# A change to a kernel

A Trainium2 kernel in Tile for eight cores. Each change is traced through the code before it is run; then its result is given, and at the end why.

## The inputs

From the reference program:

~~~python
D_MODEL = 1024
BATCH = 1
SEQ = 256
DEPTH = 2
CTX_LEN = 256
GRID_W = 64
N_EVEN = (DEPTH + 1) // 2
N_ODD = DEPTH // 2
RMS_EPS = 1e-6
ADA_STD = 0.5 * D_MODEL ** -0.5
A_HEADS = 4
A_DK = 128
A_DV = 128
A_CHUNK = 64
A_WIDTH = A_HEADS * A_DV
B_GROUPS = 4
B_CH = 128
B_CHUNK = 128
B_WIDTH = B_GROUPS * B_CH
MIX_WIDTH = A_WIDTH + B_WIDTH
EVEN_IN = 3 * A_HEADS * A_DK + 2 * A_WIDTH + 2 * B_WIDTH
C_HEADS = 8
C_NOPE = 128
C_ROPE = 64
C_V = 128
C_QRANK = 384
C_KVRANK = 256
C_IN = C_QRANK + C_KVRANK + C_ROPE
Q_BLOCK = 128
ROPE_THETA = 10000.0
ATTN_SCALE = (C_NOPE + C_ROPE) ** -0.5
M_GROUPS = 4
M_PER_GROUP = 8
M_EXPERTS = M_GROUPS * M_PER_GROUP
M_TOPK = 2
M_FF = 512
M_ROWS = 256
kernel_name = 'hybrid_hgrn2_gmlp_mla_hmoe_dit'
_drawn_inputs = setup_float32
def setup_float32(seed: int = 0) -> dict:
    key = jax.random.key(0)
    ks = iter(jax.random.split(key, 32))
    nrm = lambda shape, s: jax.random.normal(next(ks), shape, jnp.float32) * s
    gain = lambda shape: 1.0 + nrm(shape, 0.01)
    D = D_MODEL
    return {
        'x': nrm((BATCH, SEQ, D), 1.0),
        'c': nrm((BATCH, D), 1.0),
        'ctx': nrm((BATCH, CTX_LEN, D), 1.0),
        'c_ctx': nrm((D,), 1.0),
        'ada_w': nrm((DEPTH, D, 6 * D), ADA_STD),
        'ada_b': nrm((DEPTH, 6 * D), 0.01),
        'norm_mix_g': gain((DEPTH, D)),
        'norm_ffn_g': gain((DEPTH, D)),
        'ev_w_in': nrm((N_EVEN, D, EVEN_IN), D ** -0.5),
        'ev_lb_logits': nrm((N_EVEN + 1, A_HEADS * A_DK), 0.1),
        'ev_onorm_g': gain((N_EVEN, A_DV)),
        'ev_sgu_g': gain((N_EVEN, B_WIDTH)),
        'ev_w_s': nrm((N_EVEN, B_GROUPS, B_CHUNK, B_CHUNK), B_CHUNK ** -0.5),
        'ev_b_s': 1.0 + nrm((N_EVEN, B_GROUPS, B_CHUNK), 0.01),
        'ev_w_out': nrm((N_EVEN, MIX_WIDTH, D), MIX_WIDTH ** -0.5),
        'od_w_in': nrm((N_ODD, D, C_IN), D ** -0.5),
        'od_q_norm_g': gain((N_ODD, C_QRANK)),
        'od_w_uq': nrm((N_ODD, C_QRANK, C_HEADS * (C_NOPE + C_ROPE)), C_QRANK ** -0.5),
        'od_kv_norm_g': gain((N_ODD, C_KVRANK)),
        'od_w_ukv': nrm((N_ODD, C_KVRANK, C_HEADS * (C_NOPE + C_V)), C_KVRANK ** -0.5),
        'od_w_out': nrm((N_ODD, C_HEADS * C_V, D), (C_HEADS * C_V) ** -0.5),
        'moe_w_r1': nrm((DEPTH, D, M_GROUPS), D ** -0.5),
        'moe_b_r1': nrm((DEPTH, M_GROUPS), 0.01),
        'moe_w_r2': nrm((DEPTH, M_GROUPS, D, M_PER_GROUP), D ** -0.5),
        'moe_b_r2': nrm((DEPTH, M_GROUPS, M_PER_GROUP), 0.01),
        'moe_w_gu': nrm((DEPTH, M_EXPERTS, D, 2 * M_FF), D ** -0.5),
        'moe_w_dn': nrm((DEPTH, M_EXPERTS, M_FF, D), M_FF ** -0.5),
        'final_g': gain((D,)),
    }
def setup_float32(seed=0):
    import zlib
    import numpy as np
    out = dict(_drawn_inputs(seed))
    spreads = {}
    factors = {'ctx': 2.858,
     'ada_b': 3.233,
     'norm_mix_g': 6.736,
     'norm_ffn_g': 5.628,
     'ev_lb_logits': 3.142,
     'ev_onorm_g': 8.0,
     'ev_sgu_g': 8.0,
     'ev_b_s': 8.0,
     'od_q_norm_g': 22.312,
     'od_kv_norm_g': 37.821,
     'moe_b_r1': 7.78,
     'moe_b_r2': 8.0,
     'final_g': 38.539}
    for name, (base, spread) in spreads.items():
        noise = np.random.default_rng([zlib.crc32(name.encode()), seed]).standard_normal(out[name].shape)
        drawn = base * np.exp(spread * noise) if base else spread * noise
        out[name] = __import__('jax').numpy.asarray(drawn.astype(out[name].dtype))
    for name, factor in factors.items():
        out[name] = (out[name] * factor).astype(out[name].dtype)
    return out
def setup_inputs():
    return {k: jnp.asarray(v).astype(jnp.bfloat16) for k, v in setup_float32(0).items()}
~~~

## The kernel

This version passes the check below. Parts that the changes do not touch are left out, as marked.

~~~python
import concourse.tile as tile, concourse.bass as bass
from concourse import mybir
import numpy as np
import ml_dtypes
dt = mybir.dt
A = mybir.AluOpType
F = mybir.ActivationFunctionType
f32, bf = dt.float32, dt.bfloat16
AX = mybir.AxisListType
DBG = None
E8 = ("core_a", "core_b", "hbm")
RG = [list(range(8))]
EPS = 1e-6
def input_shard_spec():
    return {
        "ada_w": (None, None, E8),
        "ada_b": (None, E8),
        "moe_w_gu": (None, E8, None, None),
        "moe_w_dn": (None, E8, None, None),
    }
def _const_tables():
    eye = np.eye(128, dtype=np.float32)
# ... lines 23 to 29 left out
    iota = np.tile(np.arange(1, 65, dtype=np.float32)[None], (128, 1))
# ... lines 31 to 49 left out
    for p in range(8):
# ... lines 51 to 53 left out
        if st == 0:
            core[p, :64, 4:68] = cos[:, 64 * q:64 * q + 64]
            core[p, :64, 68:132] = sin[:, 64 * q:64 * q + 64]
        else:
            core[p, :64, 4:68] = 1
    return big.astype(ml_dtypes.bfloat16), rope, core
def kernel(tc, ins, outs):
    nc = tc.nc
    V, S, G, T, D = nc.vector, nc.scalar, nc.gpsimd, nc.tensor, nc.sync
    def dbg(n, ap):
        if DBG is None:
            return
        d = nc.dram_tensor("dbg_" + n, list(ap.shape), ap.dtype)
        DBG[n] = "dbg_" + n
        D.dma_start(out=d[:], in_=ap)
    pid = nc.partition_id()
    head = pid // 2
    st = pid % 2
    blk = pid // 4
    half = (pid // 2) % 2
    from contextlib import ExitStack
    es = ExitStack()
    with es:
        sb = es.enter_context(tc.tile_pool(name="sb", bufs=1))
        ps = es.enter_context(tc.tile_pool(name="ps", bufs=8, space=bass.MemoryType.PSUM))
        wpool = es.enter_context(tc.tile_pool(name="wp", bufs=4))
        def P(name, shape=(128, 512), dtype=f32):
            return ps.tile(list(shape), dtype, name=name, tag="b")
        def heat(n, w=512):
            hp = P("heat")
            for _ in range(n):
                T.matmul(hp[:, 0:w], identb, bigb[:, 0:w], start=True, stop=True)
        def bcast(dst, src, pattern, **kw):
            with tc.collective(replica_groups=RG, shared_outs=[dst[:]], sems=1) as cc:
                (recv,) = cc.sems
                inc = cc.remote_dma_broadcast_einops(dst[:], src[:], remote_sem=recv, **{kw.get("k", "repeat"): pattern})
                cc.wait_inc(recv, inc, acquire=[dst[:]])
        tb, trope, tcore = _const_tables()
        NB = tb.shape[1]
        bigb = sb.tile([128, NB], bf, name="bigb")
        big = sb.tile([128, NB], f32, name="big")
        corec = sb.tile([128, 132], f32, name="corec")
        vecA = sb.tile([28, 128], bf, name="vecA")
        vecB = sb.tile([50, 128], bf, name="vecB")
        ident = big[:, 0:128]
        mfwd = big[:, 128:256]
        mrev = big[:, 256:384]
        identb = bigb[:, 0:128]
        upperb = bigb[:, 384:512]
        iota = big[:, 512:576]
        m8 = big[:, 576:592].rearrange("p (a b) -> p a b", a=2)
        hmask = big[:, 592:594]
        vt = sb.tile([128, 94], f32, name="vt")
        cm = sb.tile([128, 8, 4], bf, name="cm")
        fx = corec[:, 0:1]
        xT = sb.tile([128, 8, 64], f32, name="xT")
        wro = [sb.tile([128, 8, 36], bf, name=f"wro{l}") for l in range(2)]
        rbias = [sb.tile([64, 36], bf, name=f"rbias{l}") for l in range(2)]
        modall = [sb.tile([128, 48, 2], f32, name=f"modall{l}") for l in range(2)]
        modown = [sb.tile([128, 48], f32, name=f"modown{l}") for l in range(2)]
        e0 = ExitStack()
        s0w = e0.enter_context(tc.tile_pool(name="s0", bufs=1))
        eA = ExitStack()
        sA = eA.enter_context(tc.tile_pool(name="sA", bufs=1))
        xt = sA.tile([128, 2, 1024], bf, name="xt")
        xo = s0w.tile([64, 1024], bf, name="xo")
        adaw = [sA.tile([128, 8, 768], bf, name="adaw0"), None]
        def ld_split(dst, src, nsp, eng=None):
            K = dst.shape[1]
            w = K // nsp
            for i in range(nsp):
                (eng or D).dma_start(out=dst[:, i * w:(i + 1) * w], in_=src[:, i * w:(i + 1) * w])
        def gate(t, ev, n):
            st_ = t.shape[1] // n
            G.tensor_copy(t[0:1, 0:t.shape[1]:st_, 0:1].rearrange("p a b -> p (a b)"), ev[0:1, 0:n])
        D.dma_start(out=vecA[0:8, :], in_=ins["c"][0].rearrange("(k p) -> k p", p=128))
        S.dma_start(out=vecA[8:16, :], in_=ins["c_ctx"][:].rearrange("(k p) -> k p", p=128))
        S.dma_start(out=vecA[16:28, :], in_=ins["ada_b"][:, :].rearrange("l (k p) -> (l k) p", p=128))
        S.dma_start(out=corec[:], in_=nc.inline_tensor(tcore, name="tcore")[bass.ds(pid, 1)].rearrange("a p f -> p (a f)"))
        D.dma_start(out=bigb[:], in_=nc.inline_tensor(tb, name="tb")[:])
        adaw_src = ins["ada_w"][0].rearrange("(k p) n -> p k n", p=128)
        D.dma_start(out=adaw[0][:, 0:4], in_=adaw_src[:, 0:4])
        D.dma_start(out=adaw[0][:, 4:8], in_=adaw_src[:, 4:8])
        with tc.If(st < 1) as cmp:
            D.dma_start(out=xt[:], in_=ins["x"][0].rearrange("(t p) d -> p t d", p=128))
        with cmp.Else():
            D.dma_start(out=xt[:], in_=ins["ctx"][0].rearrange("(t p) d -> p t d", p=128))
        ones = sb.tile([128, 128], f32, name="ones")
        G.memset(ones[:], 1.0)
        warm = sb.tile([1, 2], f32, name="warm")
        S.activation(warm[:], ones[0:1, 0:2], F.Tanh)
        mhalf = sb.tile([128, 4], f32, name="mhalf")
        G.memset(mhalf[:], -0.5)
        S.dma_start(out=vecB[34:50, :], in_=ins["norm_mix_g"][:, :].rearrange("l (k p) -> (l k) p", p=128))
        S.dma_start(out=vecB[24:26, :], in_=ins["ev_lb_logits"][:, bass.ds(head * 128, 128)])
        S.dma_start(out=vecB[31:32, :], in_=ins["ev_onorm_g"][:, :])
        S.dma_start(out=vecB[32:34, :], in_=ins["ev_sgu_g"][0][bass.ds(half * 256, 256)].rearrange("(k p) -> k p", p=128))
        S.dma_start(out=vecB[0:16, :], in_=ins["norm_ffn_g"][:, :].rearrange("l (k p) -> (l k) p", p=128))
        S.dma_start(out=vecB[16:24, :], in_=ins["final_g"][:].rearrange("(k p) -> k p", p=128))
        S.dma_start(out=vecB[26:29, :], in_=ins["od_q_norm_g"][0].rearrange("(k p) -> k p", p=128))
        S.dma_start(out=vecB[29:31, :], in_=ins["od_kv_norm_g"][0].rearrange("(k p) -> k p", p=128))
        hx = sb.tile([64, 2], f32, name="hx")
        G.memset(hx[:, 0:1], 0.5)
        G.tensor_scalar(hx[:, 1:2], corec[0:64, 0:1], 0.5, None, A.mult)
        onesb = sb.tile([128, 128], bf, name="onesb")
        G.memset(onesb[:], 1.0)
        rmask = []
        for i, zc in enumerate((0, 63)):
            rm = s0w.tile([128, 4, 64], f32, name=f"rmask{i}")
            G.memset(rm[:], 1.0)
            G.memset(rm[:, :, zc:zc + 1], 0.0)
            rmask.append(rm[:].rearrange("p a b -> p (a b)"))
        V.tensor_copy(big[:], bigb[:])
        win = ins["ev_w_in"][0]
        def wld(dst, off, n):
            D.dma_start(out=dst, in_=win[:, bass.ds(off, n)].rearrange("(k p) n -> p k n", p=128))
        wf1 = s0w.tile([128, 8, 128], bf, name="wf1")
        wf2 = s0w.tile([128, 8, 128], bf, name="wf2")
        wig = s0w.tile([128, 8, 256], bf, name="wig")
        wq = s0w.tile([128, 8, 128], bf, name="wq")
        wv = s0w.tile([128, 8, 512], bf, name="wv")
        wu = s0w.tile([128, 8, 256], bf, name="wu")
        wld(wf1[:], head * 128 + 512, 128)
        wld(wf2[:], head * 128 + 1024, 128)
        pv = P("pv", (128, 28), bf)
        T.transpose(pv[:], vecA[:], identb[:28, :28])
        V.tensor_copy(vt[:, 0:28], pv[:])
        cs = s0w.tile([128, 16], f32, name="cs")
        S.activation(cs[:], vt[:, 0:16], F.Tanh, scale=0.5)
        V.scalar_tensor_tensor(cs[:], cs[:], 1.0, vt[:, 0:16], A.add, A.mult)
        V.tensor_scalar(cs[:], cs[:], 0.5, None, A.mult)
        csv = cs[:].rearrange("p (s k) -> p k s", s=2)
        V.tensor_copy(cm[:, :, 0:2], csv)
        V.tensor_tensor(cm[:, :, 2:4], csv, cm[:, :, 0:2], A.subtract)
        ss = s0w.tile([128, 2], f32, name="ss")
        junk = sA.tile([128, 1024], bf, name="junk")
        junk2 = sA.tile([128, 1024], bf, name="junk2")
        S.activation(junk[:], xt[:, 0, :], F.Square, accum_out=ss[:, 0:1])
        V.scalar_tensor_tensor(junk2[:], xt[:, 1, :], 1.0, xt[:, 1, :], A.mult, A.mult, accum_out=ss[:, 1:2])
        rs = s0w.tile([128, 2], f32, name="rs")
        V.tensor_scalar(rs[:], ss[:], 1.0 / 1024, EPS, A.mult, A.add)
        G.tensor_tensor(rs[:], rs[:], mhalf[:, 0:2], A.pow)
        dgh = sA.tile([128, 2, 128], bf, name="dgh")
        dgl = sA.tile([128, 2, 128], bf, name="dgl")
        for t in range(2):
            V.tensor_scalar(dgh[:, t, :], ident, rs[:, t:t + 1], None, A.mult)
            V.scalar_tensor_tensor(dgl[:, t, :], ident, rs[:, t:t + 1], dgh[:, t, :], A.mult, A.subtract)
        def adaln(l):
            pa = P(f"pa{l}", (128, 6, 4))
            for p in range(6):
                for k in range(8):
                    T.matmul(pa[:, p, :], adaw[l][:, k, p * 128:(p + 1) * 128], cm[:, k, :], start=(k == 0), stop=(k == 7))
            ml = sb.tile([128, 6, 2], f32, name=f"ml{l}")
            V.tensor_tensor(ml[:], pa[:, :, 0:2], vt[:, 16 + 6 * l:22 + 6 * l].unsqueeze(2).broadcast_to([128, 6, 2]), A.add)
            V.tensor_tensor(ml[:], pa[:, :, 2:4], ml[:], A.add)
            return ml
        def adaln_ex(l, ml):
            ma = modall[l]
            with tc.collective(replica_groups=RG, shared_outs=[ma[:]], sems=1) as cc:
                (recv,) = cc.sems
                inc = cc.remote_dma_broadcast_einops(ma[:].rearrange("p (r k) s -> p r (k s)", r=8), ml[:].rearrange("p k s -> p (k s)"), remote_sem=recv, repeat="R p f -> S p R f")
                cc.wait_inc(recv, inc, acquire=[ma[:]])
            V.tensor_copy(modown[l][:], ma[:, :, bass.ds(st, 1)].rearrange("p a b -> p (a b)"))
        heat(6)
        ml0 = adaln(0)
        adaln_ex(0, ml0)
        def gate2(ap):
            G.tensor_copy(ap, ml0[0:1, 0:ap.shape[-1], 0])
        wsr = s0w.tile([128, 2, 128], bf, name="wsr")
        bsb = s0w.tile([128, 2, 128], bf, name="bsb")
# ... lines 224 to 229 left out
        gate2(xo[0:1, 0:1])
        wld(wig[:, :, 0:128], head * 128 + 1536, 128)
        wld(wig[:, :, 128:256], head * 128 + 2048, 128)
        wld(wq[:], head * 128, 128)
        wld(wv[:, :, 0:256], half * 256 + 3072, 256)
        wld(wv[:, :, 256:512], (half * -256) + 3328, 256)
        wld(wu[:], half * 256 + 2560, 256)
        D.dma_start(out=wsr[:], in_=ins["ev_w_s"][0][bass.ds(half * 2, 2)].rearrange("g t s -> t g s"))
        D.dma_start(out=bsb[:], in_=ins["ev_b_s"][0][bass.ds(half * 2, 2)].rearrange("(o g) t -> o g t", o=1).broadcast_to([128, 2, 128]))
        with tc.If(st < 1) as cmp:
            D.dma_start(out=xo[:], in_=ins["x"][0][bass.ds(head * 64, 64), :])
        with cmp.Else():
            D.dma_start(out=xo[:], in_=ins["ctx"][0][bass.ds(head * 64, 64), :])
        wo = sb.tile([128, 8, 1024], bf, name="wo", tag="wo")
        gate(wo, modown[0], 4)
        ld_split(wo, ins["ev_w_out"][0].rearrange("(k p) n -> p k n", p=128), 4)
        def ld_router(l):
            D.dma_start(out=wro[l][:, :, 0:4], in_=ins["moe_w_r1"][l].rearrange("(k p) n -> p k n", p=128))
            for g in range(4):
                D.dma_start(out=wro[l][:, :, 4 + 8 * g:12 + 8 * g], in_=ins["moe_w_r2"][l][g].rearrange("(k p) n -> p k n", p=128))
            D.dma_start(out=rbias[l][:, 0:4], in_=ins["moe_b_r1"][l:l + 1, :].broadcast_to([64, 4]))
            D.dma_start(out=rbias[l][:, 4:36], in_=ins["moe_b_r2"][l:l + 1].rearrange("o g e -> o (g e)").broadcast_to([64, 32]))
        G.tensor_copy(wro[0][0:1, 0, 0:36:4], modown[0][0:1, 0:9])
        ld_router(0)
        moew = {}
        scrA = wpool.tile([128, 4096], f32, name="scrA", tag="gu")
        scrB = wpool.tile([128, 4, 2, 256], f32, name="scrB", tag="dn")
        def load_exp(l, e, ev=None):
            g_ = wpool.tile([128, 8, 1024], bf, name=f"gu{l}{e}", tag="gu")
            d_ = wpool.tile([128, 4, 1024], bf, name=f"dn{l}{e}", tag="dn")
            if ev is not None:
                gate(g_, ev, 4)
                gate(d_, ev, 2)
            ld_split(g_, ins["moe_w_gu"][l, e].rearrange("(k p) n -> p k n", p=128), 4)
            ld_split(d_, ins["moe_w_dn"][l, e].rearrange("(k p) n -> p k n", p=128), 2)
            moew[l, e] = (g_, d_)
        load_exp(0, 0, modown[0])
        pvB = P("pvB", (128, 50), bf)
        T.transpose(pvB[:], vecB[:], identb[:50, :50])
        V.tensor_copy(vt[:, 44:94], pvB[:])
        gs0 = s0w.tile([128, 8], f32, name="gs0")
        V.scalar_tensor_tensor(gs0[:], modown[0][:, 8:16], 1.0, vt[:, 78:86], A.add, A.mult)
        hTh = s0w.tile([128, 8, 256], bf, name="hTh")
        hTl = s0w.tile([128, 8, 256], bf, name="hTl")
        htmp = [sA.tile([128, 2, 256], f32, name=f"htmp{i}") for i in range(4)]
        for kp in range(4):
            ph = P(f"ph{kp}", (128, 2, 256))
            for kk_ in range(2):
                k = 2 * kp + kk_
                for t in range(2):
                    o_ = ph[:, kk_, t * 128:(t + 1) * 128]
                    T.matmul(o_, xt[:, t, k * 128:(k + 1) * 128], dgh[:, t, :], start=True, stop=False)
                    T.matmul(o_, xt[:, t, k * 128:(k + 1) * 128], dgl[:, t, :], start=False, stop=True)
            ht = htmp[kp]
            for kk_ in range(2):
                k = 2 * kp + kk_
                S.activation(hTh[:, k, :], ph[:, kk_, :], F.Identity, bias=modown[0][:, k:k + 1], scale=gs0[:, k:k + 1])
                if kp == 2:
                    S.activation(ht[:, kk_, :], ph[:, kk_, :], F.Identity, bias=modown[0][:, k:k + 1], scale=gs0[:, k:k + 1])
                    continue
                V.tensor_scalar(ht[:, kk_, :], ph[:, kk_, :], gs0[:, k:k + 1], modown[0][:, k:k + 1], A.mult, A.add)
            (G if kp < 2 else V).tensor_tensor(hTl[:, 2 * kp:2 * kp + 2, :], ht[:], hTh[:, 2 * kp:2 * kp + 2, :], A.subtract)
        hT = (hTh, hTl)
        hb = [s0w.tile([128, 8, 128], bf, name=f"hb{i}") for i in range(2)]
        eA.close()
        eB = ExitStack()
        s0 = eB.enter_context(tc.tile_pool(name="sB", bufs=1, reuse_waits="tile"))
        def acc(out, lhs, rhs, K, hl=2, k0=0):
            n = K * hl
            i = 0
            for z in range(hl):
                for k in range(k0, k0 + K):
                    T.matmul(out, lhs(k, z), rhs(k, z), start=(i == 0), stop=(i == n - 1))
                    i += 1
        pf = P("pf", (128, 2, 256))
        for i, w in enumerate((wf1, wf2)):
            acc(pf[:, i, :], lambda k, z: w[:, k, :], lambda k, z: hT[z][:, k, :], 8)
        th, lf, kk, bb = (scrB[:, i_] for i_ in range(4))
        S.activation(th, pf[:], F.Tanh, scale=0.5)
        lbv = s0.tile([128, 4], f32, name="lbv")
        V.tensor_tensor(lbv[:, 0:1], vt[:, 68:69], vt[:, 69:70], A.subtract)
        S.activation(lbv[:, 1:2], lbv[:, 0:1], F.Tanh, scale=0.5)
        V.tensor_scalar(lbv[:, 2:3], lbv[:, 1:2], -0.25, 0.25, A.mult, A.add)
        V.tensor_scalar(lbv[:, 3:4], lbv[:, 1:2], 0.25, 0.75, A.mult, A.add)
        B1, A1 = lbv[:, 2:3], lbv[:, 3:4]
        nB1 = s0.tile([128, 1], f32, name="nB1")
        V.tensor_scalar(nB1[:], B1, -1.0, None, A.mult)
        onh = s0.tile([128, 1], f32, name="onh")
        V.tensor_scalar(onh[:], vt[:, 75:76], 0.5, None, A.mult)
        vv = s0.tile([128, 2, 128], f32, name="vv")
        sg = s0.tile([128, 2, 128], f32, name="sg")
        tg = s0.tile([128, 2, 128], f32, name="tg")
        pi = P("pi", (128, 2, 256))
        for t in range(2):
            acc(pi[:, t, :], lambda k, z: hT[z][:, k, t * 128:128 + t * 128], lambda k, z: wig[:, k, :], 8)
        S.activation(tg[:], pi[:, :, 128:256], F.Tanh, scale=0.5)
        S.copy(vv[:], pi[:, :, 0:128])
        V.scalar_tensor_tensor(sg[:], tg[:], 1.0, pi[:, :, 128:256], A.add, A.mult)
        pq = P("pq", (128, 256))
        acc(pq[:], lambda k, z: wq[:, k, :], lambda k, z: hT[z][:, k, :], 8)
        V.tensor_copy(hb[0][:], hTh[:, :, bass.ds(blk * 128, 128)])
        V.tensor_copy(hb[1][:], hTl[:, :, bass.ds(blk * 128, 128)])
        pvv = P("pvv")
        acc(pvv[:], lambda k, z: hb[z][:, k, :], lambda k, z: wv[:, k, :], 8)
        pu = P("pu", (128, 2, 128))
        for g in range(2):
            acc(pu[:, g, :], lambda k, z: wu[:, k, g * 128:(g + 1) * 128], lambda k, z: hb[z][:, k, :], 8)
        S.activation(lf, th, F.Ln, bias=A1, scale=B1)
        V.tensor_scalar(kk, th, nB1[:], B1, A.mult, A.add)
        V.tensor_tensor_scan(bb[:, 0, :], rmask[0], lf[:, 0, :], 0.0, A.mult, A.add)
        V.tensor_tensor_scan(bb[:, 1, ::-1], rmask[1][:, ::-1], lf[:, 1, ::-1], 0.0, A.mult, A.add)
        enb = s0.tile([128, 2, 256], f32, name="enb")
        eb = s0.tile([128, 2, 256], f32, name="eb")
        for i in range(2):
            S.activation(enb[:, i, :], bb[:, i, :], F.Exp, scale=-1.0)
            S.activation(eb[:, i, :], bb[:, i, :], F.Exp)
        qT = s0.tile([128, 2, 2, 64], f32, name="qT")
        S.copy(qT[:].rearrange("p t c x -> p (t c x)"), pq[:])
        gv = s0.tile([128, 512], f32, name="gv")
        S.activation(gv[:], pvv[:], F.Gelu_apprx_tanh)
        uT = s0.tile([128, 2, 128], f32, name="uT")
        S.activation(uT[:], pu[:], F.Gelu_apprx_tanh)
        OF = ((0, 64, 63, 0), (64, 0, 0, 1))
        kd, qc, DD, ktT = [], [], [], []
        ptt = P("ptt", (128, 2, 2, 128))
        for i in range(2):
# ... lines 356 to 358 left out
            kd_ = s0.tile([128, 2, 2, 64], f32, name=f"kd{i}")
            V.tensor_tensor(kd_[:].rearrange("p t c x -> p (t c x)"), kk[:, i, :], enb[:, i, :], A.mult)
            d_ = s0.tile([128, 2, 2], f32, name=f"dd{i}")
            V.tensor_copy(d_[:, :, s_:s_ + 1], eb4[:, :, s_, dl:dl + 1])
            V.tensor_tensor(d_[:, :, f_:f_ + 1], eb4[:, :, f_, dl:dl + 1], eb4[:, :, s_, dl:dl + 1], A.mult)
            kl = s0.tile([128, 2, 2, 64], f32, name=f"kl{i}")
# ... lines 365 to 367 left out
            kT_ = s0.tile([128, 2, 128], f32, name=f"ktT{i}")
            S.copy(kT_[:], ptt[:, i])
            ktT.append(kT_)
            kd.append(kd_[:].rearrange("p t c x -> p (t c x)"))
            DD.append([d_[:, t, f_:f_ + 1] for t in range(2)])
        pS = [P(f"pS{i}", (128, 2, 128)) for i in range(2)]
        Sst = s0.tile([128, 2, 128], f32, name="Sst")
        dsc = s0.tile([128, 2, 128], f32, name="dsc")
        for i in range(2):
# ... lines 377 to 380 left out
            V.tensor_tensor(Sst[:, i, :], Sst[:, i, :], pS[i][:, 1 - t1, :], A.add)
            S.copy(dsc[:, i, :], pS[i][:, t1, :])
        snd = s0.tile([128, 4, 2, 2, 64], bf, name="snd")
        hrv = s0.tile([128, 8, 128], bf, name="hrv")
        Srv = scrA[:, 0:2048].rearrange("p (r f) -> p r f", r=8)
        grv = scrA[:, 2048:4096].bitcast(bf).rearrange("p (r f) -> p r f", r=8)
        mixT = s0.tile([128, 8, 2, 64], bf, name="mixT")
        with tc.collective(replica_groups=RG, shared_outs=[Srv, grv, hrv[:]], sems=3) as cc:
# ... lines 389 to 391 left out
            for i in range(2):
                o1, o2, dl, t1 = OF[i]
                cA, cB, cC = (0, 1, 2) if i == 0 else (2, 1, 0)
                f_, s_ = o1 // 64, o2 // 64
                eb4 = eb[:, i, :].rearrange("p (t c x) -> p t c x", t=2, c=2)
                q_ = s0.tile([128, 2, 3, 64], f32, name=f"qc{i}")
# ... lines 398 to 402 left out
            for i in range(2):
                o1, o2, dl, t1 = OF[i]
                cA, cB, cC = (0, 1, 2) if i == 0 else (2, 1, 0)
                msk = mfwd if i == 0 else mrev
                psc = P(f"psc{i}", (128, 2, 192))
                for t in range(2):
                    T.matmul(psc[:, t, :], kd[i][:, t * 128:(t + 1) * 128], qc[i][:, t].rearrange("p c x -> p (c x)"), start=True, stop=True)
                sT = s0.tile([128, 2, 128], f32, name=f"sT{i}")
# ... lines 411 to 420 left out
            bst = s0.tile([128, 6], f32, name="bst")
            bag = s0.tile([128, 2], f32, name="bag")
            V.bn_stats(bst[:], gv[:])
            V.bn_aggr(bag[:], bst[:])
            lrs = s0.tile([128, 1], f32, name="lrs")
            V.tensor_scalar(lrs[:], bag[:, 1:2], EPS, None, A.add)
            G.tensor_tensor(lrs[:], lrs[:], mhalf[:, 0:1], A.pow)
            vn = s0.tile([128, 256], f32, name="vn")
# ... lines 429 to 432 left out
            wsT = s0.tile([128, 2, 128], f32, name="wsT")
# ... lines 434 to 437 left out
            gm = s0.tile([128, 2, 128], f32, name="gm")
# ... lines 439 to 441 left out
            gmz = s0.tile([128, 2, 2, 128], bf, name="gmz")
            S.copy(gmz[:, 0], gm[:])
            V.tensor_tensor(gmz[:, 1], gm[:], gmz[:, 0], A.subtract)
            incG = cc.remote_dma_broadcast_einops(grv, gmz[:].rearrange("p z g t -> p (z g t)"), remote_sem=semG, repeat="R p f -> S p R f")
            cc.wait_inc(semG, incG, acquire=[grv])
            S0 = s0.tile([128, 2, 128], f32, name="S0")
            V.tensor_scalar(S0[:].rearrange("p i v -> p (i v)"), Srv.rearrange("p (h s) f -> p h s f", s=2)[:, bass.ds(head, 1), 1, :].rearrange("p h f -> p (h f)"), fx, None, A.mult)
            S1 = s0.tile([128, 2, 128], f32, name="S1")
            for i in range(2):
                t1 = OF[i][3]
                V.scalar_tensor_tensor(S1[:, i, :], S0[:, i, :], DD[i][t1], dsc[:, i, :], A.mult, A.add)
            for t in range(2):
                for i in range(2):
                    qi = qc[i][:, t, 1:3] if i == 0 else qc[i][:, t, 0:2]
                    T.matmul(po[t][:], qi.rearrange("p c x -> p (c x)"), (S0 if t == OF[i][3] else S1)[:, i, :], start=False, stop=(i == 1))
            oss = s0.tile([128, 2], f32, name="oss")
            og = s0.tile([128, 2, 128], f32, name="og")
# ... lines 459 to 467 left out
            for s_ in range(2):
                S.activation(snd[:, :, s_, 0, :], pot[:], F.Copy, scale=onh[:])
            for s_ in range(2):
                V.scalar_tensor_tensor(snd[:, :, s_, 1, :], pot[:], onh[:], snd[:, :, s_, 0, :], A.mult, A.subtract)
            incH = cc.remote_dma_broadcast_einops(hrv[:], snd[:].rearrange("p q s c t -> p (q s) (c t)"), remote_sem=semH, rearrange="R p S f -> S p R f")
            cc.wait_inc(semH, incH, acquire=[hrv[:]])
        e_x = sb.tile([128, 8, 64], f32, name="tmpx")
        def resid(xv, pyv, l, g, sl=slice(0, 8)):
            n_ = sl.stop - sl.start
            gate_ = modown[l][:, g * 8 + sl.start:g * 8 + sl.stop].unsqueeze(2).broadcast_to([128, n_, 64])
            V.tensor_tensor(e_x[:, sl], pyv, gate_, A.mult)
            V.tensor_tensor(xv[:, sl], xv[:, sl], e_x[:, sl], A.add)
        pxt = P("pxt", (128, 8, 64), bf)
        for k in range(8):
            T.transpose(pxt[:, k, :], xo[:, k * 128:(k + 1) * 128], identb[:64, :64])
        S.copy(xT[:], pxt[:])
        g6 = grv.rearrange("p (a b s) (z g t) -> p a b s z g t", a=2, b=2, z=2, g=2)
        for b in range(2):
            for g in range(2):
                V.tensor_copy(mixT[:, 4 + 2 * b + g], g6[:, bass.ds(blk, 1), b, bass.ds(st, 1), :, g, bass.ds(half * 64, 64)].rearrange("p a s z t -> p (a s z) t"))
        pyg = P("pyg", (128, 8, 64))
        for d in range(8):
            acc(pyg[:, d, :], lambda k, z: wo[:, k, d * 128:(d + 1) * 128], lambda k, z: mixT[:, k, z, :], 4, 2, 4)
        S.copy(mixT[:, 0:4, :, :].rearrange("p h z t -> p h (z t)"), hrv[:].rearrange("p (h s) f -> p h s f", s=2)[:, :, bass.ds(st, 1), :].rearrange("p h s f -> p h (s f)"))
        resid(xT, pyg[:], 0, 2)
        py = P("py", (128, 8, 64))
# ... lines 494 to 500 left out
        el = es.enter_context(tc.tile_pool(name="late", bufs=1, reuse_waits="tile"))
        wuq = el.tile([128, 3, 256], bf, name="wuq")
        wukv = el.tile([128, 2, 256], bf, name="wukv")
        rope = el.tile([64, 512], f32, name="rope")
        sq = sb.tile([128, 8, 64], f32, name="sq")
        hh = sb.tile([128, 8, 64], f32, name="hh")
        hhl = sb.tile([128, 2, 8, 64], bf, name="hhl")
        stv = sb.tile([64, 2], f32, name="stv")
        dgs = sb.tile([64, 2, 64], f32, name="dgs")
# ... lines 510 to 524 left out
        def normmod(l, vcol, si, nm):
            gsx = sb.tile([128, 8], f32, name="gsx" + nm)
            V.scalar_tensor_tensor(gsx[:], modown[l][:, (si + 1) * 8:(si + 2) * 8], 1.0, vt[:, vcol:vcol + 8], A.add, A.mult)
            rp = colstat(xT[:], [(0, 8, 1024)], nm)
            V.tensor_tensor(hh[:], xT[:], gsx[:].unsqueeze(2).broadcast_to([128, 8, 64]), A.mult)
            V.tensor_tensor(hh[:], hh[:], rp[:, 0, :].unsqueeze(1).broadcast_to([128, 8, 64]), A.mult)
            V.tensor_tensor(hh[:], hh[:], modown[l][:, si * 8:(si + 1) * 8].unsqueeze(2).broadcast_to([128, 8, 64]), A.add)
            S.copy(hhl[:, 0], hh[:])
            V.tensor_tensor(hhl[:, 1], hh[:], hhl[:, 0], A.subtract)
        iotab = sb.tile([128, 64], bf, name="iotab")
        V.tensor_copy(iotab[:], iota)
        def moe(l, after_w=None, after_combine=None):
            em = ExitStack()
            m = em.enter_context(tc.tile_pool(name=f"moe{l}", bufs=1, reuse_waits="tile"))
            HL = 2 if l == 0 else 1
            normmod(l, 44 + 8 * l, 3, f"f{l}")
            dbg(f"h2_{l}", hh[:])
            NP = 4
            ydt = f32 if l == 0 else bf
            yb = [m.tile([128, 8, 128], ydt, name=f"yb{i}") for i in range(NP)]
            for i in range(NP):
                G.memset(yb[i][:], 0.0)
            ht = [m.tile([64, 1024], bf, name=f"ht{z}", tag=f"ht{z}") for z in range(HL)]
            hall = [m.tile([128, 4, 1024], bf, name=f"hall{z}", tag=f"hall{z}") for z in range(HL)]
            wall = m.tile([128, 4, 32], f32, name="wall")
            W = m.tile([64, 32], f32, name="W")
            with tc.collective(replica_groups=RG, shared_outs=[h_[:] for h_ in hall] + [wall[:]], sems=HL + 1) as cc:
                def bc16(dst, src, sem):
                    inc = 0
                    for a in range(4):
                        inc += cc.remote_dma_broadcast_einops(dst[:, a, :], src[a * 16:(a + 1) * 16, :], remote_sem=sem, repeat="R p c -> S (R p) c")
                    cc.wait_inc(sem, inc, acquire=[dst[:]])
# ... lines 557 to 559 left out
                for z in range(HL):
# ... lines 561 to 563 left out
                    pts.append(pt)
                    (S.copy if z == 0 else V.tensor_copy)(ht[z][:], pt[:])
                bc16(hall[0], ht[0], cc.sems[0])
                L = m.tile([64, 36], f32, name="L")
                V.tensor_tensor(L[:], pl[:], rbias[l][:], A.add)
                sc = m.tile([64, 8], f32, name="sc")
                V.tensor_reduce(sc[:, 0:1], L[:, 0:4], axis=AX.X, op=A.max)
                gmk = m.tile([64, 4], f32, name="gmk")
                V.tensor_scalar(gmk[:], L[:, 0:4], sc[:, 0:1], -1e30, A.is_lt, A.mult)
                Lm = m.tile([64, 4, 8], f32, name="Lm")
                V.tensor_tensor(Lm[:], L[:, 4:36].rearrange("p (g e) -> p g e", g=4), gmk[:].unsqueeze(2).broadcast_to([64, 4, 8]), A.add)
                Lf = Lm[:].rearrange("p g e -> p (g e)")
                t8 = m.tile([64, 8], f32, name="t8")
                V.max(t8[:], Lf)
                V.tensor_scalar(sc[:, 3:4], t8[:, 0:1], -1.0, None, A.mult)
                ex = m.tile([64, 32], f32, name="ex")
                S.activation(ex[:], Lf, F.Exp, bias=sc[:, 3:4])
                V.tensor_scalar(sc[:, 1:2], sc[:, 0:1], -1.0, None, A.mult)
                e4 = m.tile([64, 4], f32, name="e4")
                S.activation(e4[:], L[:, 0:4], F.Exp, bias=sc[:, 1:2], accum_out=sc[:, 2:3])
                V.scalar_tensor_tensor(W[:], Lf, t8[:, 1:2], ex[:], A.is_ge, A.mult, accum_out=sc[:, 4:5])
                V.tensor_tensor(sc[:, 5:6], sc[:, 4:5], sc[:, 2:3], A.mult)
                V.reciprocal(sc[:, 6:7], sc[:, 5:6])
                V.tensor_scalar(W[:], W[:], sc[:, 6:7], hx[:, l:l + 1], A.mult, A.mult)
                dbg(f"W{l}", W[:])
                bc16(wall, W, cc.sems[HL])
                if HL == 2:
                    bc16(hall[1], ht[1], cc.sems[1])
            if after_w is not None:
                after_w(wall[:, 0, :])
            mk = m.tile([128, 4, 4], bf, name="mk")
            V.tensor_scalar(mk[:], wall[:, :, bass.ds(pid * 4, 4)], 0.0, None, A.is_gt)
            mkf = mk[:].rearrange("p a e -> p (a e)")
            pp = P(f"pp{l}", (128, 20))
# ... lines 598 to 600 left out
            pos = m.tile([128, 4, 4], f32, name="pos")
            V.tensor_tensor(pos[:].rearrange("p a e -> p (a e)"), pp[:, 0:16], mkf, A.mult)
            posb = m.tile([128, 4, 4], bf, name="posb")
            oh = m.tile([128, 4, 4, 64], bf, name="oh")
            def onehot():
                V.tensor_copy(posb[:], pos[:])
                for a in range(4):
                    V.tensor_tensor(oh[:, a], posb[:, a].unsqueeze(2).broadcast_to([128, 4, 64]), iotab[:].unsqueeze(1).broadcast_to([128, 4, 64]), A.is_equal)
            onehot()
            wl = m.tile([128, 4, 4], f32, name="wl")
            V.tensor_copy(wl[:], wall[:, :, bass.ds(pid * 4, 4)])
            whl = m.tile([128, 4, 8], bf, name="whl")
            V.tensor_copy(whl[:, :, 0:4], wl[:])
# ... lines 614 to 617 left out
            cmx = m.tile([1, 1], f32, name="cmx")
            V.tensor_reduce(cmx[:], pcn[0:1, :], axis=AX.X, op=A.max)
            cmi = m.tile([1, 1], dt.int32, name="cmi")
            V.tensor_copy(cmi[:], cmx[:])
            xg = m.tile([128, HL, 8, 256], bf, name="xg")
            at = [m.tile([128, HL, 4, 64], bf, name=f"at{e}") for e in range(4)]
            tgs = [m.tile([128, 4, 64], f32, name=f"tgm{i}", tag=f"tgm{i}") for i in range(2)]
            def experts(ohT, at, nm):
                pw = P(f"pw{nm}", (128, 2, 8))
                ws = m.tile([128, 2], f32, name="ws" + nm)
                wst = m.tile([128, 2, 8], f32, name="wst" + nm)
                for z in range(HL):
                    for dp in range(4):
                        pg = P(f"pg{nm}{z}{dp}", (128, 2, 256))
                        for d2 in range(2):
                            d = 2 * dp + d2
                            for a in range(4):
                                T.matmul(pg[:, d2, :], hall[z][:, a, d * 128:(d + 1) * 128], oh[:, a].rearrange("p e j -> p (e j)"), start=(a == 0), stop=(a == 3))
                        (S.copy if dp % 2 == 0 else V.tensor_copy)(xg[:, z, 2 * dp:2 * dp + 2, :], pg[:])
                for pr in range(2):
                    pt = P(f"poh{nm}{pr}", (128, 4, 128), bf)
# ... lines 639 to 645 left out
                for e in range(4):
# ... lines 647 to 650 left out
                    tg = tgs[e % 2]
                    S.activation(tg[:], pgu[:, 0:4, :], F.Tanh, scale=0.5)
                    V.scalar_tensor_tensor(tg[:], tg[:], 1.0, pgu[:, 0:4, :], A.add, A.mult)
                    if HL == 2:
                        V.tensor_tensor(tg[:], tg[:], pgu[:, 4:8, :], A.mult)
                        S.copy(at[e][:, 0], tg[:])
                        V.tensor_tensor(at[e][:, 1], tg[:], at[e][:, 0], A.subtract)
                    else:
                        V.tensor_tensor(at[e][:, 0], tg[:], pgu[:, 4:8, :], A.mult)
                return ws
            def down(eo, ws, at, nm):
                for nh in range(2):
                    for pr in range(2):
                        pd = P(f"pd{nm}{pr}{nh}")
                        for ee in (2 * pr, 2 * pr + 1):
                            o_ = (ee % 2) * 64
                            acc(pd[o_:o_ + 64, :], lambda k, z: at[ee][:, z, k, :], lambda k, z: moew[l, ee][1][:, k, nh * 512:(nh + 1) * 512], 4, HL)
                        S.activation(eo[:, pr, 0, nh * 512:(nh + 1) * 512], pd[:], F.Copy, scale=ws[:, pr:pr + 1])
                        if HL == 2:
                            V.scalar_tensor_tensor(eo[:, pr, 1, nh * 512:(nh + 1) * 512], pd[:], ws[:, pr:pr + 1], eo[:, pr, 0, nh * 512:(nh + 1) * 512], A.mult, A.subtract)
            def combine(ohT, eo, d, nm):
                nr = 8 if l == 0 else 4
                pc = P(f"pc{nm}{d}", (128, nr, 64))
                i = 0
                for pr in range(2):
                    for z in range(HL):
                        T.matmul(pc[:].rearrange("p r t -> p (r t)"), eo[:, pr, z, d * 128:(d + 1) * 128], ohT[:, pr, 0:8:8 // nr].rearrange("p r a c -> p r (a c)"), start=(i == 0), stop=(i == 2 * HL - 1))
                        i += 1
                yv = yb[d // 2][:, 0:8:8 // nr, (d % 2) * 64:(d % 2) * 64 + 64]
                V.tensor_tensor(yv, pc[:], yv, A.add)
            ohT = m.tile([128, 2, 8, 4, 16], bf, name="ohT")
            eo = m.tile([128, 2, HL, 1024], bf, name="eo")
            wsm = experts(ohT, at, f"m{l}")
            ohT2 = m.tile([128, 2, 8, 4, 16], bf, name="ohT2", tag="ht0")
            eo2 = m.tile([128, 2, HL, 1024], bf, name="eo2")
            atx = m.tile([128, 2, HL, 4, 64], bf, name="atx", **({"tag": "ht1"} if HL == 2 else {}))
# ... lines 687 to 698 left out
            yr = [m.tile([128, 2, 8, 128], ydt, name=f"yr{i}", **({"tag": f"hall{i}"} if HL == 2 else {})) for i in range(2)]
# ... lines 700 to 720 left out
        def aw0(ev):
            load_exp(0, 2, ev)
            load_exp(0, 3, ev)
            adaw[1] = sb.tile([128, 8, 768], bf, name="adaw1", tag="wo")
            gate(adaw[1], ev, 4)
            ld_split(adaw[1], ins["ada_w"][1].rearrange("(k p) n -> p k n", p=128), 4)
        def ac0():
            adaln_ex(1, adaln(1))
        moe(0, aw0, ac0)
        e1 = ExitStack()
        s1 = e1.enter_context(tc.tile_pool(name="s1", bufs=1, reuse_waits="tile"))
        wi = sb.tile([128, 8, 768], bf, name="wi", tag="wo")
# ... lines 733 to 735 left out
        gate(wuq, xT[:, 7, :], 1)
        D.dma_start(out=wuq[:, :, 0:192], in_=ins["od_w_uq"][0][:, bass.ds(pid * 192, 192)].rearrange("(k p) n -> p k n", p=128))
        gate(wukv, xT[:, 7, :], 1)
        D.dma_start(out=wukv[:], in_=ins["od_w_ukv"][0][:, bass.ds(pid * 256, 256)].rearrange("(k p) n -> p k n", p=128))
        D.dma_start(out=rope[:], in_=nc.inline_tensor(trope, name="trope")[:])
        ld_router(1)
        load_exp(1, 0, xT[:, 7, :])
        wo1 = s1.tile([128, 8, 1024], bf, name="wo1")
# ... lines 744 to 759 left out
        pj = s1.tile([128, 6, 64], f32, name="pj")
# ... lines 761 to 763 left out
        kr2 = s1.tile([64, 64], f32, name="kr2")
        V.tensor_tensor(pj[0:64, 5, :], pkr[:, 0, :], corec[0:64, 4:68], A.mult)
        V.tensor_tensor(kr2[:], pkr[:, 1, :], corec[0:64, 68:132], A.mult)
        V.tensor_tensor(pj[0:64, 5, :], pj[0:64, 5, :], kr2[:], A.add)
        for c in range(5):
            V.scalar_tensor_tensor(pj[:, c, :], pj[:, c, :], vt[:, 70 + c:71 + c], rq[:, 0 if c < 3 else 1, :], A.mult, A.mult)
        pjk = s1.tile([128, 2, 3, 64], bf, name="pjk")
        pjq = s1.tile([128, 2, 3, 64], bf, name="pjq")
        pak = s1.tile([128, 8, 384], bf, name="pak")
        paq = s1.tile([128, 8, 384], bf, name="paq")
        with tc.collective(replica_groups=RG, shared_outs=[pak[:], paq[:]], sems=2) as cc:
            for i_, (src_, buf_, dst_) in enumerate(((pj[:, 3:6], pjk, pak), (pj[:, 0:3], pjq, paq))):
                S.copy(buf_[:, 0], src_)
                V.tensor_tensor(buf_[:, 1], src_, buf_[:, 0], A.subtract)
                inc = cc.remote_dma_broadcast_einops(dst_[:], buf_[:].rearrange("p z c t -> p (z c t)"), remote_sem=cc.sems[i_], repeat="R p f -> S p R f")
# ... lines 779 to 789 left out
        qn = s1.tile([128, 256], f32, name="qn")
        S.copy(qn[:], pqn[:].rearrange("p a b -> p (a b)"))
        kn = s1.tile([128, 512], f32, name="kn")
        S.copy(kn[:], pkn[:].rearrange("p a b -> p (a b)"))
        qr = s1.tile([64, 2, 256], f32, name="qr")
        V.tensor_tensor(qr[:], pqr[:].rearrange("p c a b -> p c (a b)"), rope[:].rearrange("p (c t) -> p c t", c=2), A.mult)
        V.tensor_tensor(qr[:, 0], qr[:, 0], qr[:, 1], A.add)
        krf = s1.tile([64, 8, 64], f32, name="krf")
        V.tensor_tensor(krf[:], pv4[0:64, :, 0, 2, :], pv4[0:64, :, 1, 2, :], A.add)
        kvh = s1.tile([128, 2, 8, 64], bf, name="kvh")
        V.tensor_copy(kvh[:].rearrange("p c r t -> p r c t"), pv4[:, :, 0, 0:2, :])
        vb = s1.tile([128, 4, 128], bf, name="vb")
        pvb = P("pvb", (128, 4, 128))
        for t in range(4):
            acc(pvb[:, t, :], lambda k, z: kvh[:, k, 2 * t:2 * t + 2, :].rearrange("p r t -> p (r t)"), lambda k, z: wukv[:, k, 128:256], 2, 1)
        S.copy(vb[:], pvb[:])
        osn = s1.tile([128, 4, 2, 64], bf, name="osn")
        SCL = float(192 ** -0.5)
        mx = s1.tile([128, 6], f32, name="mx")
        poT = P("poT", (128, 256))
        for t in range(2):
# ... lines 811 to 815 left out
            pb = s1.tile([128, 512], bf, name=f"pb{t}")
            S.activation(pb[:], psc[:], F.Exp, bias=mx[:, t:t + 1], scale=SCL, accum_out=mx[:, 2 + t:3 + t])
            V.reciprocal(mx[:, 4 + t:5 + t], mx[:, 2 + t:3 + t])
            V.tensor_scalar(pb[:], pb[:], mx[:, 4 + t:5 + t], None, A.mult)
# ... lines 820 to 822 left out
            pbT = s1.tile([128, 4, 128], bf, name=f"pbT{t}")
# ... lines 824 to 826 left out
        for s_ in range(2):
            (S.copy if s_ == 0 else V.tensor_copy)(osn[:, :, s_, :], poT[:].rearrange("p (q t) -> p q t", q=4))
        orv = s1.tile([128, 8, 64], bf, name="orv")
        with tc.collective(replica_groups=RG, shared_outs=[orv[:]], sems=1) as cc:
# ... lines 831 to 844 left out
        fin = es.enter_context(tc.tile_pool(name="fin", bufs=1, reuse_waits="tile"))
        fo = fin.tile([64, 2, 512], bf, name="fo")
        fa = [fin.tile([64, 8, 512], bf, name=f"fa{i}") for i in range(2)]
        with tc.collective(replica_groups=RG, shared_outs=[f_[:] for f_ in fa], sems=2) as cc:
            for hf in range(2):
                pfo = P(f"pfo{hf}", (64, 512))
                for k in range(4):
                    T.transpose(pfo[:, k * 128:(k + 1) * 128], hh[:, hf * 4 + k, :], ident)
                (S.copy if hf == 0 else V.tensor_copy)(fo[:, hf], pfo[:])
                inc = cc.remote_dma_broadcast_einops(fa[hf][:], fo[:, hf], remote_sem=cc.sems[hf], repeat="R p f -> S p R f")
                cc.wait_inc(cc.sems[hf], inc, acquire=[fa[hf][:]])
# ... lines 856 to 858 left out
~~~

## The check

Each version is built for the chip and then run in the instruction-level simulator with its race detector on. The run must end, and the outputs must be finite and agree with the reference within bounds. A version can fail by a data race, a semaphore race, a deadlock, NaN or inf, wrong values, a read of memory that it has not written, or a refusal by the build. The simulator fills memory that was never written with NaN and refuses most reads of bytes that still belong to an earlier tile. Tile gives a tile its slot at its first write; tiles of one tag take their slots in the order in which the code first writes them, while other ready work may be reordered; a deadlock over slots is found when the kernel is built.

## Change 1, to the kernel above

~~~diff
--- before.py
+++ after.py
@@ -129,7 +129,6 @@
         D.dma_start(out=vecA[0:8, :], in_=ins["c"][0].rearrange("(k p) -> k p", p=128))
         S.dma_start(out=vecA[8:16, :], in_=ins["c_ctx"][:].rearrange("(k p) -> k p", p=128))
         S.dma_start(out=vecA[16:28, :], in_=ins["ada_b"][:, :].rearrange("l (k p) -> (l k) p", p=128))
-        S.dma_start(out=corec[:], in_=nc.inline_tensor(tcore, name="tcore")[bass.ds(pid, 1)].rearrange("a p f -> p (a f)"))
         D.dma_start(out=bigb[:], in_=nc.inline_tensor(tb, name="tb")[:])
         adaw_src = ins["ada_w"][0].rearrange("(k p) n -> p k n", p=128)
         D.dma_start(out=adaw[0][:, 0:4], in_=adaw_src[:, 0:4])
@@ -144,17 +143,8 @@
         S.activation(warm[:], ones[0:1, 0:2], F.Tanh)
         mhalf = sb.tile([128, 4], f32, name="mhalf")
         G.memset(mhalf[:], -0.5)
-        S.dma_start(out=vecB[34:50, :], in_=ins["norm_mix_g"][:, :].rearrange("l (k p) -> (l k) p", p=128))
-        S.dma_start(out=vecB[24:26, :], in_=ins["ev_lb_logits"][:, bass.ds(head * 128, 128)])
-        S.dma_start(out=vecB[31:32, :], in_=ins["ev_onorm_g"][:, :])
-        S.dma_start(out=vecB[32:34, :], in_=ins["ev_sgu_g"][0][bass.ds(half * 256, 256)].rearrange("(k p) -> k p", p=128))
-        S.dma_start(out=vecB[0:16, :], in_=ins["norm_ffn_g"][:, :].rearrange("l (k p) -> (l k) p", p=128))
-        S.dma_start(out=vecB[16:24, :], in_=ins["final_g"][:].rearrange("(k p) -> k p", p=128))
-        S.dma_start(out=vecB[26:29, :], in_=ins["od_q_norm_g"][0].rearrange("(k p) -> k p", p=128))
-        S.dma_start(out=vecB[29:31, :], in_=ins["od_kv_norm_g"][0].rearrange("(k p) -> k p", p=128))
         hx = sb.tile([64, 2], f32, name="hx")
         G.memset(hx[:, 0:1], 0.5)
-        G.tensor_scalar(hx[:, 1:2], corec[0:64, 0:1], 0.5, None, A.mult)
         onesb = sb.tile([128, 128], bf, name="onesb")
         G.memset(onesb[:], 1.0)
         rmask = []
@@ -173,13 +163,23 @@
         wq = s0w.tile([128, 8, 128], bf, name="wq")
         wv = s0w.tile([128, 8, 512], bf, name="wv")
         wu = s0w.tile([128, 8, 256], bf, name="wu")
+        D.dma_start(out=corec[:], in_=nc.inline_tensor(tcore, name="tcore")[bass.ds(pid, 1)].rearrange("a p f -> p (a f)"))
         wld(wf1[:], head * 128 + 512, 128)
         wld(wf2[:], head * 128 + 1024, 128)
+        G.tensor_scalar(hx[:, 1:2], corec[0:64, 0:1], 0.5, None, A.mult)
         pv = P("pv", (128, 28), bf)
         T.transpose(pv[:], vecA[:], identb[:28, :28])
         V.tensor_copy(vt[:, 0:28], pv[:])
         cs = s0w.tile([128, 16], f32, name="cs")
         S.activation(cs[:], vt[:, 0:16], F.Tanh, scale=0.5)
+        S.dma_start(out=vecB[34:50, :], in_=ins["norm_mix_g"][:, :].rearrange("l (k p) -> (l k) p", p=128))
+        S.dma_start(out=vecB[24:26, :], in_=ins["ev_lb_logits"][:, bass.ds(head * 128, 128)])
+        S.dma_start(out=vecB[31:32, :], in_=ins["ev_onorm_g"][:, :])
+        S.dma_start(out=vecB[32:34, :], in_=ins["ev_sgu_g"][0][bass.ds(half * 256, 256)].rearrange("(k p) -> k p", p=128))
+        S.dma_start(out=vecB[0:16, :], in_=ins["norm_ffn_g"][:, :].rearrange("l (k p) -> (l k) p", p=128))
+        S.dma_start(out=vecB[16:24, :], in_=ins["final_g"][:].rearrange("(k p) -> k p", p=128))
+        S.dma_start(out=vecB[26:29, :], in_=ins["od_q_norm_g"][0].rearrange("(k p) -> k p", p=128))
+        S.dma_start(out=vecB[29:31, :], in_=ins["od_kv_norm_g"][0].rearrange("(k p) -> k p", p=128))
         V.scalar_tensor_tensor(cs[:], cs[:], 1.0, vt[:, 0:16], A.add, A.mult)
         V.tensor_scalar(cs[:], cs[:], 0.5, None, A.mult)
         csv = cs[:].rearrange("p (s k) -> p k s", s=2)
@@ -283,11 +283,11 @@
             ht = htmp[kp]
             for kk_ in range(2):
                 k = 2 * kp + kk_
-                S.activation(hTh[:, k, :], ph[:, kk_, :], F.Identity, bias=modown[0][:, k:k + 1], scale=gs0[:, k:k + 1])
                 if kp == 2:
                     S.activation(ht[:, kk_, :], ph[:, kk_, :], F.Identity, bias=modown[0][:, k:k + 1], scale=gs0[:, k:k + 1])
-                    continue
-                V.tensor_scalar(ht[:, kk_, :], ph[:, kk_, :], gs0[:, k:k + 1], modown[0][:, k:k + 1], A.mult, A.add)
+                else:
+                    V.tensor_scalar(ht[:, kk_, :], ph[:, kk_, :], gs0[:, k:k + 1], modown[0][:, k:k + 1], A.mult, A.add)
+            S.copy(hTh[:, 2 * kp:2 * kp + 2, :], ht[:])
             (G if kp < 2 else V).tensor_tensor(hTl[:, 2 * kp:2 * kp + 2, :], ht[:], hTh[:, 2 * kp:2 * kp + 2, :], A.subtract)
         hT = (hTh, hTl)
         hb = [s0w.tile([128, 8, 128], bf, name=f"hb{i}") for i in range(2)]
~~~

### Trace

1. The hunks, in order.
 - Hunk 1 removes the load of `corec` ([128,132] f32) from the ScalarE queue near the start.
 - Hunk 2 removes eight ScalarE loads into `vecB` (rows 0 to 49) and the GpSimd op that writes `hx[:, 1:2]` from `corec[0:64, 0:1]`.
 - Hunk 3 puts the `corec` load on the sync queue before `wld(wf1...)`, the `hx` op after `wld(wf2...)`, and the eight `vecB` loads after the Tanh into `cs`.
 - Hunk 4 computes `ht` in f32 first, then writes `hTh[:, 2*kp:2*kp+2, :]` with one `S.copy` in place of two activations from PSUM. No tag, semaphore or shape changes.

2. `corec` readers. Is any read placed before the new write? `fx = corec[:, 0:1]` is only a view. The first reading instruction is `G.tensor_scalar(hx[:, 1:2], corec[0:64, 0:1], 0.5, ...)`, now after the load in code order. The later ones are `S0` with `fx`, and `corec[0:64, 4:68]` and `68:132` for rope. Tile records the read after write and makes the semaphore wait. The load has source `[1,128,132]` rearranged to `[128,132]`, unchanged; the sync engine has to hold `pid` for `bass.ds(pid, 1)`, and it already uses `head`, derived from `pid`, in `wld`. This closes on the load line standing first.

3. `hx` readers. `hx[:, l:l+1]` is read in `moe`, long after. Column 0 comes from `G.memset(hx[:, 0:1], 0.5)`, column 1 from the moved op. Both are SBUF operands on GpSimd, which is legal. Is `hx` used between the old and new position? The printed lines between show no use. Closed.

4. `vecB` rows. The loads cover 34..49, 24..25, 31, 32..33, 0..15, 16..23, 26..28, 29..30: 16+2+1+2+16+8+3+2 = 50 rows, all of them. The only printed reader is `T.transpose(pvB[:], vecB[:], identb[:50, :50])`, after `load_exp(0, 0, modown[0])`, far below the new place. Lines 224 to 229 are left out; they stand after the new place too, so a read there would also follow the writes. `vt[:, 44:94]` is written from that transpose, so its readers keep their order.

5. ScalarE queue neighbours. The eight loads now follow `S.activation(cs[:], vt[:, 0:16], F.Tanh, scale=0.5)`, which waits for `vt`, the transpose of `vecA`, and the three `vecA` loads ahead of it. Can this form a cycle? None of those waits on `vecB`. On the sync queue `corec` follows `xt` and precedes `wf1`; its destination is a fresh `sb` tile, so it waits for no earlier access to that tile. GpSimd's `hx` op waits for `corec` and precedes `rs` pow; `corec` does not depend on GpSimd. The `If(st < 1)` block stays whole, with nothing moved into it. No cycle.

6. Hunk 4, coverage. For kp = 0, kk_ = 0,1: `ht[:, 0]` and `ht[:, 1]` come from `V.tensor_scalar`, then `S.copy(hTh[:, 0:2, :], ht[:])`, shapes [128,2,256] on both sides. kp = 2: both halves from `S.activation(ht...)`, then copy to `hTh[:, 4:6]`. kp = 3: the else branch, then `hTh[:, 6:8]`. All eight k are written before `hTl` for that pair and before `acc(pf...)`. `ht = htmp[kp]` is its own tile for each kp, four names, so no reuse.

7. Hunk 4, values. Old: `hTh` was the bf16 rounding of ScalarE's affine and `hTl` the rounded VectorE difference. New: `hTh` is the bf16 rounding of `ht`, and `hTl = ht - hTh`. Does the sum still represent h? Yes: hTh + hTl is ht up to a bf16 residue, and the split is the exact residue of one number. For kp = 0, 1, 3 the earlier split also summed to `ht`. `S.copy` from f32 SBUF to bf16 SBUF is an ordinary cast used elsewhere, as in `S.copy(hhl[:, 0], hh[:])`. For VectorE, `ht` is f32 with pointer scalars `gs0` and `modown[0]`, both f32, meeting the shared-dtype rule that the Trainium skill states for scalar operands.

8. PSUM `ph`. Formerly ScalarE and VectorE both read each bank; now one engine reads it. The Trainium skill's PSUM page says two engines in one bank and quadrant collide; there are fewer readers now, and Tile orders them with the TensorE writes. The slot release depends on all remaining accessors. No new conflict.

9. Lifetime. `htmp` lives in `sA`, closed by `eA.close()`; the new copies read it before that line, as `hTl` did. Pool `sB` then takes that space, so its releases must include `S.copy`; Tile generates a release dependent on all accessors. Closed. No tile was added, so space is unchanged. The left-out `colstat`, `experts` and `_const_tables` parts do not touch these names as far as the printed lines show.

10. Forecast. The riskiest new access is `S.copy(hTh..., ht[:])`, whose source is filled by the two-trip loop right before it; `corec` is closed by the load standing before `hx`. Nothing found fails, so a pass is expected.

Verdict before the run: it passes the check (chance of passing: 95 in 100).

### Result

The version passed the check.

## Why change 1 passed

A near version read memory that it had not written, or went out of bounds:

~~~text
concourse.bass_interp.WorkerFailure: Worker process crashed during simulation: 1 (exit code 1), 2 (exit code 1), 3 (exit code 1), 4 (exit code 1), 5 (exit code 1), 6 (exit code 1), 7 (exit code 1), 8 (exit code 1)
Worker 1 raised RuntimeError: Attempt to read data for sbuf tensor corec_112 (id: 8) accessed memory that's uninitialized
(The other workers' errors are in this exception's `raised`, and on stderr.)
~~~

From that version to this one:

~~~diff
--- before.py
+++ after.py
@@ -146,5 +146,4 @@
         hx = sb.tile([64, 2], f32, name="hx")
         G.memset(hx[:, 0:1], 0.5)
-        G.tensor_scalar(hx[:, 1:2], corec[0:64, 0:1], 0.5, None, A.mult)
         onesb = sb.tile([128, 128], bf, name="onesb")
         G.memset(onesb[:], 1.0)
@@ -168,4 +167,5 @@
         wld(wf1[:], head * 128 + 512, 128)
         wld(wf2[:], head * 128 + 1024, 128)
+        G.tensor_scalar(hx[:, 1:2], corec[0:64, 0:1], 0.5, None, A.mult)
         pv = P("pv", (128, 28), bf)
         T.transpose(pv[:], vecA[:], identb[:28, :28])
~~~

The place most open to breaking is `corec`. The change moves its only printed writer from `S.dma_start(out=corec[:], ...)` near the start of the kernel to `D.dma_start(out=corec[:], ...)` just before `wld(wf1[:], ...)`, and its first printed reading instruction is `G.tensor_scalar(hx[:, 1:2], corec[0:64, 0:1], 0.5, None, A.mult)`. That reader has to move with it.

Here it stands after `wld(wf2[:], ...)`, so the write comes first in code order, and Tile makes the read wait for the DMA. The earlier `fx = corec[:, 0:1]` is only a view and reads nothing.

The near version left the reader right after `G.memset(hx[:, 0:1], 0.5)`, ahead of the load. No earlier write existed for a dependency to point at. All eight workers stopped; worker 1's message names `corec_112` as uninitialized, and the others' texts are not printed. The two hunks that move this one line are the whole difference. In the kernel before the change the early load on `S` covered the early reader.

The deciding rule comes from the code's order and Tile's tracking of earlier writes; the message confirms it.

The rest holds too: the eight `vecB` loads fill all 50 rows before the `pvB` transpose, and `S.copy(hTh[:, 2 * kp:2 * kp + 2, :], ht[:])` follows both writes of `ht`.

On a chip. No chip run of this version is shown, and a pass in the simulator leaves that open.

The trace in hindsight. The forecast was right. Step 2 decided it: it found the first reading instruction of `corec` and placed the load ahead of it, which is the fault the near version shows. The result settles the doubts of steps 4 and 5 about `vecB` and a cycle.

Step 7 is false in "rounded VectorE difference": `(G if kp < 2 else V)` puts kp 0 and 1 on GpSimd. Its "exact residue" is false as well, since `hTl` is bf16 and rounds that residue. Step 8 is false in "ScalarE and VectorE both read each bank": for kp = 2 the old code read `ph` on ScalarE alone; both engines read it for kp 0, 1 and 3. None of these carries the verdict.

To carry over. When a change moves the load of a tile later in the code, list every instruction that reads the tile and check that each one still stands after the new load; a small setup op such as the one writing `hx` from `corec` is easily left behind.
